# A change to a kernel

A Trainium2 kernel in raw Bass. Each change is traced through the code before it is run; then its result is given, and at the end why.

## The inputs

From the reference program:

~~~python
D_MODEL = 1024
BATCH = 1
SEQ = 512
DEPTH = 1
HEAD_DIM = 64
BLOCK = 128
RMS_EPS = 1e-6
SUBLN_EPS = 1e-5
A_HEADS = 4
A_QK = A_HEADS * 2 * HEAD_DIM
A_WIDTH = A_HEADS * 2 * HEAD_DIM
B_HEADS = 8
B_KV_HEADS = 2
B_GROUP = B_HEADS // B_KV_HEADS
B_WIDTH = B_HEADS * HEAD_DIM
B_KV = B_KV_HEADS * HEAD_DIM
WINDOW = 128
C_HEADS = 8
C_WIDTH = C_HEADS * HEAD_DIM
N_BRANCH = 3
SPLITS = (A_QK, A_QK, A_WIDTH, A_WIDTH,
          B_WIDTH, B_KV, B_KV, B_WIDTH,
          C_WIDTH, C_WIDTH, C_WIDTH, C_HEADS, C_WIDTH,
          N_BRANCH * D_MODEL)
D_IN = sum(SPLITS)
D_MIX = D_MODEL
RG_WIDTH = 3 * D_MIX // 8
HG_WIDTH = 3 * D_MIX // 8
SC_WIDTH = D_MIX - RG_WIDTH - HG_WIDTH
RG_HEADS = RG_WIDTH // HEAD_DIM
HG_HEADS = HG_WIDTH // HEAD_DIM
RG_CONV = 4
SC_CONV = 3
FFN_CONV = 3
RG_C = 8.0
HG_CHUNK = 64
D_FF = 2816
PLE_DIM = 256
EPS = 1e-6
N_PROJ = sum(PROJ_SIZES)
PROJ_SPLITS = [int(s) for s in np.cumsum(PROJ_SIZES)[:-1]]
_drawn_inputs = setup_inputs
def setup_inputs(seed=0):
    out = dict(first_inputs(seed))
    for name, value in second_inputs(seed + 1).items():
        if name != "x":
            out[name + "_2"] = value
    return out
def setup_inputs(seed=0):
    import zlib
    import numpy as np
    out = dict(_drawn_inputs(seed))
    spreads = {}
    factors = {'b_forget': 4.293,
     'lambda_k1': 5.141,
     'lambda_q2': 5.392,
     'subln_gain': 3.149,
     'sinks': 5.693,
     'rg_b_r_2': 23.66,
     'rg_b_i_2': 8.0,
     'mix_out_gain_2': 4.162,
     'norm_ffn_gain_2': 4.993,
     'final_norm_gain_2': 8.078}
    for name, (base, spread) in spreads.items():
        noise = np.random.default_rng([zlib.crc32(name.encode()), seed]).standard_normal(out[name].shape)
        drawn = base * np.exp(spread * noise) if base else spread * noise
        out[name] = __import__('jax').numpy.asarray(drawn.astype(out[name].dtype))
    for name, factor in factors.items():
        out[name] = (out[name] * factor).astype(out[name].dtype)
    return out
~~~

## The kernel

This version passes the check below. Parts that the changes do not touch are left out, as marked.

~~~python
import math
from contextlib import ExitStack
import numpy as np
import concourse.bass as bass
from concourse import mybir
F32 = mybir.dt.float32
F32R = mybir.dt.float32r
U8 = mybir.dt.uint8
ALU = mybir.AluOpType
ACT = mybir.ActivationFunctionType
P = 128
T = 512
H = T // 2
KD = 8
BLK = 4
# ... lines 16 to 21 left out
WK = [3, 4, 5, 6, 7, 0, 1, 2]
# ... lines 23 to 32 stand in the diff
LAM_INIT = 0.8 - 0.6 * math.exp(-0.3 * 0)
# ... lines 34 to 40 left out
    at = 0
# ... lines 42 to 48 left out
NVEC = _vec_table()
# ... lines 50 to 63 stand in the diff
    tm("win", KC, 4)
# ... lines 65 to 83 left out
    for c in (GA, GB):
        for t in range(4):
            fm("win", c + P * t)
    for i, (d, n) in enumerate(TURN):
# ... lines 88 to 95 stand in the diff
    units.append([("wo", 7, P * d, P) for d in range(2)])
# ... lines 97 to 108 left out
    for d in range(NFIRST, 8):
        units.append([("wout", k, P * d, P) for k in WK])
# ... lines 111 to 119 stand in the diff
        fm("ple_g", P * d)
    return [u[i:i + n] for u in units for n in [len(u) if u[-1][3] < P else BLK] for i in range(0, len(u), n)]
# ... lines 122 to 126 left out
class Plan:
    def __init__(self):
        self.steps = []
# ... lines 130 to 136 stand in the diff
                self.load_of[p, x] = n
                if x == "A12":
# ... lines 139 to 147 left out
        for n, _ in self.units:
            self.last_load.append(max([-1 if n is None else n, *self.last_load[-1:]]))
        self.bank, self.before, self.holder, self.turn = {}, {}, {}, {}
# ... lines 151 to 155 left out
    def add(self, *step):
        self.steps.append(step)
    def take(self, ring, tile):
        banks = {"main": (0, 1, 2, 3), "first2": (0, 1), "last2": (2, 3), "ups": (0, 1, 2), "S": (), "Y": (7,), "m3": (0, 1, 2), "x5": (3, 4, 5, 6, 7),
                 "x4": (3, 4), "all": (0, 1, 2, 3, 4, 5, 6, 7)}[ring]
        if ring == "S":
            banks = self.score_banks
        if ring in ("S", "main", "first2", "last2", "ups"):
            self.hold(min(banks, key=lambda b: self.held.get(b, -1)), tile)
            return
        n = self.turn.get(ring, 0)
        self.turn[ring] = n + 1
        self.hold(banks[n % len(banks)], tile)
    def take_any(self, tile, keep=False):
        bank = min((b for b in range(8) if b not in self.kept), key=lambda b: self.held.get(b, -1))
# ... lines 171 to 177 left out
    def hold(self, bank, tile):
        self.bank[tile] = bank
        self.before[tile] = self.holder.get(bank)
        self.clock += 1
        self.held[bank] = self.clock
        self.holder[bank] = tile
# ... lines 184 to 188 left out
        u, _, begins, _ = self.where[mat, k, col]
        if begins:
            self.split_to(u + LOOK)
    def proj(self, tile, mat, col, ks=range(KD), start=True, stop=True, between=None):
        for i, k in enumerate(ks):
            self.enter(mat, k, col)
            self.add("proj", tile, mat, col, k, start and i == 0, stop and i == len(ks) - 1, i == len(ks) - 1)
            if between:
                between(i)
    def tile(self, ring, tile, mat="win", between=None):
        self.take(ring, tile)
        self.proj(tile, mat, COLUMN[tile[0]] + P * tile[1], between=between)
    def step(self):
        self.advance(self.background)
# ... lines 203 to 218 left out
    def pipeline(self, groups):
# ... lines 220 to 223 left out
        for i in range(0, n + 6, 2):
# ... lines 225 to 256 left out
                        self.add("pre", *u)
# ... lines 258 to 264 stand in the diff
    def turns(self, units):
        kind, _, j = units[0]
# ... lines 267 to 277 left out
    def stages(self):
        add, take = self.add, self.take
# ... lines 280 to 295 left out
        self.tile("S", ("qC", 0))
# ... lines 297 to 300 left out
        self.tile("S", ("qC", 1))
# ... lines 302 to 312 left out
        for half, ms in ((0, (2, 3, 0, 1)), (1, range(4))):
# ... lines 314 to 372 left out
        for d in range(3):
# ... lines 374 to 390 stand in the diff
            elif i >= 10 and i % 2 == 0:
# ... lines 392 to 394 left out
            add("up_out", n, d)
# ... lines 396 to 402 stand in the diff
            self.proj(("wo", d), "wo", P * d, range(7), stop=False)
# ... lines 404 to 411 left out
    def second(self, add, take):
        tick, take, release = self.tick, self.take_any, self.release
        def tile(name, t, between=None):
            take((name, t), keep=True)
            self.proj((name, t), "win2", COLUMN[name] + P * t, between=between)
        def tile_out(name, t, between=None):
# ... lines 418 to 526 left out
        for j in range(NPAIR):
            for half in range(2):
                take(("ffn", half, j))
                self.proj(("ffn", half, j), "ffn_up", 2816 * half + P * j)
                if j == 0 and half == 0:
                    take(("norm3",))
# ... lines 533 to 543 stand in the diff
            add("pp_out", d)
# ... lines 545 to 563 left out
        half_tile(1, 7)
# ... lines 565 to 570 stand in the diff
    def head_norms(self, groups):
# ... lines 572 to 584 left out
        add, take, release = self.add, self.take_any, self.release
# ... lines 586 to 600 left out
        for ps in ((0,), (1, 2)):
# ... lines 602 to 632 left out
        add = self.add
# ... lines 634 to 647 left out
        self.handles, self.points = handles, points
        self.count, self.made = {}, {}
    def up(self, name, *points, by=1):
        self.count[name] = self.count.get(name, 0) + by
        for p in points:
            self.made[p] = (name, self.count[name])
        return self.handles.get(name), by
    def at(self, *point):
        if self.points is None:
            return None, 1
        name, value = self.points.get(point, (None, 1))
        return self.handles.get(name), value
    def last(self, name):
        return self.handles.get(name), self.count[name]
class Engine:
    def __init__(self, do):
        self.do, self.passed = do, {}
    def wait_ge(self, handle, value):
        if handle is not None and self.passed.get(handle.name, 0) < value:
            self.passed[handle.name] = value
            self.do.wait_ge(handle, value)
# ... lines 669 to 674 left out
def build(nc, wall, xT, pT, vec, cst, cu8, rgw, out):
    plan = Plan()
    where, units, bank, before = plan.where, plan.units, plan.bank, plan.before
# ... lines 678 to 701 left out
    with ExitStack() as ctx:
        base = 16512
        place = {}
        def tensor_at(name, shape, dt, off):
            return nc.alloc_sbuf_tensor_at(name, shape, dt, offset=off)
# ... lines 707 to 715 left out
        def like(name, of, cols=T, dt=F32, skip=0):
            return tensor_at(name, [P, cols], dt, place[of] + skip)
# ... lines 718 to 721 left out
        whi = [ar(f"whi{i}", BLK * P + 8, F32R) for i in range(NS)]
        wlo = [ar(f"wlo{i}", BLK * P + 8, F32R) for i in range(NS)]
# ... lines 724 to 726 left out
        SM = ar("sm", 96)
        HH = ar("HH", KD * T, F32R)
        HL = ar("HL", KD * T, F32R)
        arena = ar.p
        ident, ones, bdones = (CST[:, 128 * i:128 * i + 128] for i in range(3))
        DC, DA, DB = CST[:, 384:896], CST[:, 896:1408], CST[:, 1408:1664]
# ... lines 733 to 736 left out
        eps6, eps5, one = SM[:, 0:1], SM[:, 1:2], SM[:, 2:3]
# ... lines 738 to 744 left out
        X = tensor_at("X", [P, KD * T], F32, arena)
        xk = [X[:, T * k:T * k + T] for k in range(KD)]
        hh = [HH[:, T * k:T * k + T] for k in range(KD)]
        hl = [HL[:, T * k:T * k + T] for k in range(KD)]
# ... lines 749 to 765 left out
# ... lines 766 to 775 stand in the diff
# ... lines 776 to 804 left out
        ST = a2("ST", 6 * T)
# ... lines 806 to 821 left out
        a3 = Area(arena + 4 * KD * T)
        FH = [a3(f"fh{j}", T, F32R)[:, :] for j in range(NPAIR)]
        FL = [a3(f"fl{j}", T, F32R)[:, :] for j in range(NPAIR)]
# ... lines 825 to 831 stand in the diff
# ... lines 832 to 834 left out
        t4 = [a4(f"t4{i}", T)[:, :] for i in range(4)]
# ... lines 836 to 839 left out
        def ps(*tile):
            return pb[bank[tile]][:, :]
# ... lines 842 to 867 left out
        def up(name, *points):
            return book.up(name, *points)
        def landing(name, *points):
            return book.up(name, *points, by=16)
        def at(*point):
            return book.at(*point)
        def last(name):
            return book.last(name)
# ... lines 876 to 879 left out
        def tensor(pe):
            def free(tile):
                if before[tile] is not None:
                    pe.wait_ge(*at("empty", before[tile]))
# ... lines 884 to 889 left out
            def proj(tile, mat, col, k, start, stop, ends):
                if tile[0] == "up":
                    n = tile[1].upper()
                    xh, xl, his, los = ([yhi[n, t] for t in range(4)], [ylo[n, t] for t in range(4)], "y_hi" + n,
                                        "y_lo" + n)
                else:
                    xh, xl, his, los = operands.get(tile[0], (hh, hl, "x_hi", "x_lo"))
                u, o, _, end = where[mat, k, col]
                hi, lo, b = whi[u % NS][:, o:o + P], wlo[u % NS][:, o:o + P], ps(*tile)
                if start:
                    free(tile)
# ... lines 901 to 910 stand in the diff
                pe.wait_ge(*at("warm"))
                for _ in range(WARM):
                    pe.do.matmul(pb[7][:, :], HH[:, 0:P], HH[:, 0:T], start=True, stop=True)
# ... lines 914 to 944 stand in the diff
                    for m in range(4):
                        i = pe.do.matmul(ps("kC", m), w[u % NS][:, P * m:P * m + P], x[k], start=start, stop=stop)
                        if stop and m < 3:
                            i.then_inc(*up("proj", ("full", ("kC", m))))
# ... lines 949 to 1010 left out
                    i = pe.do.matmul(ps("sums")[0:8, P * m:P * m + P], CQ[:, 8 * m:8 * m + 8], ident, start=True,
                                     stop=True)
# ... lines 1013 to 1061 left out
            def values(kind, h, i):
                n = width(kind, i) // P
                us = {"C": [("C", h - 1, i), ("C", h, i)], "A": [("A", h, i)], "B": [("B", h - 4, i), ("B", h, i)]}[kind]
                y = ("y" + kind, h if kind == "A" else h // 2 if kind == "C" else h % 4)
                if i == 0:
                    free(y)
                pe.wait_ge(*at({"C": "vC", "A": "vA", "B": "vB"}[kind], 3))
                pe.wait_ge(*at("pt", us[-1]))
                for j in range(n):
                    for kd, hd, _ in us:
                        slot, at_col = plan.slot_of[kd, hd, i]
                        pt = PTr[slot][:, at_col + P * j:at_col + P * j + P]
                        if kd == "C":
                            r = 64 * (hd % 2)
                            o, w = ps(*y)[r:r + 64, P * i:P * i + P], vC[j][:, 64 * hd:64 * hd + 64]
                        elif kd == "A":
                            o, w = ps(*y)[:, P * i:P * i + P], vA[j][:, P * hd:P * hd + P]
                        else:
                            r = 64 * (hd // 4)
                            at_key = P * (max(i - 1, 0) + j) + r
                            o, w = ps(*y)[r:r + 64, P * i:P * i + P], vB[:, at_key:at_key + 64]
                        z = pe.do.matmul(o, w, pt, start=j == 0, stop=j == n - 1)
                z.then_inc(*up("valued", *[("values", u) for u in us], *[("full", y)] * (i == 3)))
# ... lines 1085 to 1200 left out
            def half_tile(half, d):
                c = slice(H * half, H * half + H)
                b = ps("pg", d, half)[:, 0:H]
                free(("pg", d, half))
                for k in range(KD):
                    u, o, _, _ = where["ple_g", k, P * d]
                    hi, lo = whi[u % NS][:, o:o + P], wlo[u % NS][:, o:o + P]
# ... lines 1208 to 1214 left out
                z.then_inc(*up("proj", ("full", ("pg", d, half))))
            def last_sums(half):
# ... lines 1217 to 1219 left out
                pe.wait_ge(*at("sum4"))
# ... lines 1221 to 1226 stand in the diff
            follow({"begin": begin, "product7": product7, "proj": proj, "kC": kc_tiles, "norm1": first_sums,
# ... lines 1228 to 1236 left out
        def scalar(a):
# ... lines 1238 to 1242 left out
            def split(u):
                load, factor = units[u]
                if load is not None:
                    n = int(plan.offset[load + 1] - plan.offset[load])
# ... lines 1247 to 1261 stand in the diff
                if x == "A11":
                    a.wait_ge(*at("product7", p, x))
                    if p:
                        a.wait_ge(*at("u3", p - 1))
                    a.do.activation(U7, b, ACT.Copy).then_inc(*up("a_c7", ("v0", p)))
                elif x == "A12":
                    a.wait_ge(*at("product7", p, x))
# ... lines 1269 to 1354 left out
                a.wait_ge(*at("full", tile))
# ... lines 1356 to 1362 left out
            def values(kind, h, i):
                if kind == "A" and i == 3:
                    a.wait_ge(*at("yA_raw", h))
                    if h >= 3:
                        a.wait_ge(*at("yA", h - 3))
                    a.do.activation(Wr[h % 3], qA[h], ACT.Square).then_inc(*up("a_gate", ("ya_square", h)))
# ... lines 1369 to 1382 left out
                a.do.activation(th, ps(name, t), ACT.Tanh, scale=0.5).then_inc(*up("a_gate", ("tanh", name, t)))
# ... lines 1384 to 1574 left out
            def product(j):
                a.wait_ge(*at("product", j))
                a.do.activation(FH[j], cv[(3 * j + 2) % 6], ACT.Copy).then_inc(*up("xhi", ("f_hi", j)))
# ... lines 1578 to 1584 stand in the diff
                a.wait_ge(*at("full", ("pp", d)))
                a.do.activation(PP[d], ps("pp", d), ACT.Copy).then_inc(
                    *up("a_out", ("pp", d), ("empty", ("pp", d))))
            def embed(d, half):
# ... lines 1589 to 1600 stand in the diff
                a.wait_ge(*at("embedded", d, half))
                if d < 6:
                    if d > 2:
                        a.wait_ge(*at("sum4_step", d - 2))
                    a.do.activation(acc4 if d == 0 else sq4[(d - 1) % 2], xk[d], ACT.Square).then_inc(
                        *up("a_norm", ("sq4", d)))
                    a.do.activation(PP[d], xk[d], ACT.Copy, scale=vecs("final2", d)).then_inc(
# ... lines 1608 to 1612 left out
            def last_square(d):
# ... lines 1614 to 1616 left out
            def half_out(half):
# ... lines 1618 to 1626 left out
            follow({"begin": begin, "split": split, "t_sums": t_sums, "product7": product7, "first": first, "square": square,
# ... lines 1628 to 1634 left out
                    "far_scores": far_scores, "bv_out": bv_out, "rg_gate": rg_gate, "rg_decay": rg_decay,
# ... lines 1636 to 1642 stand in the diff
            def add(dst, x, y, *points, name="v_out"):
                v.do.tensor_tensor(dst, x, y, ALU.add).then_inc(*up(name, *points))
            def affine(dst, x, s1, s2, op0, op1, *points, name="v_small"):
                if op1 is None:
                    v.do.tensor_scalar(dst, x, s1, None, op0).then_inc(*up(name, *points))
                else:
                    v.do.tensor_scalar(dst, x, s1, s2, op0, op1).then_inc(*up(name, *points))
# ... lines 1650 to 1669 left out
            def split(u):
# ... lines 1671 to 1679 stand in the diff
                    if p:
                        v.wait_ge(*at("wlo", plan.unit_of[p - 1, "S4"]))
                    weights("S1", arrived["A21"], arrived["A22"], ALU.add)
                    v.wait_ge(*at("raw", plan.load_of[p, "A11"]))
# ... lines 1684 to 1690 stand in the diff
                    weights("S3", arrived["A11"], arrived["A21"], ALU.subtract)
# ... lines 1692 to 1716 stand in the diff
                step(x12, x22, x12, ALU.subtract)
# ... lines 1718 to 1725 stand in the diff
                    v.wait_ge(*at("product7", p, x))
                    v.do.tensor_tensor(dst, ps("acc", p, acc)[:, 0:H], y, ALU.add).then_inc(*up("v_c7", *points))
                if x == "S2":
                    v.wait_ge(*at("v0", p))
# ... lines 1730 to 1733 left out
                elif x == "S3":
                    v.wait_ge(*at(*gm_free[two]))
                    v.wait_ge(*last("v_c7"))
                    from_bank(g2[:, H:T], "d", W7)
                    from_bank(g2[:, 0:H], "d", U7, ("u3", p), ("empty", ("acc", p, "d")))
                    v.wait_ge(*last("v_c7"))
                    from_bank(g2[:, 0:H], "e", g2[:, 0:H], ("c21", p), ("empty", ("acc", p, "e")))
# ... lines 1741 to 1746 stand in the diff
# ... lines 1747 to 1794 left out
                mul(fx, ps("sums")[0:8, :], rst[0:8, :], ("empty", ("sums",)), name="v_small")
# ... lines 1796 to 1868 left out
            def values(kind, h, i):
                if i == 3:
                    g = h if kind == "A" else h // 2 if kind == "C" else h % 4
                    v.wait_ge(*at("full", ("y" + kind, g)))
                    v.do.tensor_copy(yout[kind][g], ps("y" + kind, g)).then_inc(
                        *up("v_gate", ("y%s_raw" % kind, g), ("empty", ("y" + kind, g)),
                            *[("y" + kind, g)] * (kind != "A")))
# ... lines 1876 to 1882 left out
                fused(th, th, 1.0, ps(name, t), ALU.add, ALU.mult, ("empty", (name, t)), name="v_gate")
# ... lines 1884 to 1914 left out
                fused(g, g, 1.0, ps("up", n, d), ALU.add, ALU.mult, ("empty", ("up", n, d)), name="v_up")
# ... lines 1916 to 2152 left out
                mul(z[:, 16:16 + T], ps("ffn", half, j), rff, ("empty", ("ffn", half, j)), name="v_conv")
# ... lines 2154 to 2162 left out
            def product(j):
# ... lines 2164 to 2167 left out
            def p_in():
                v.wait_ge(*at("p"))
                v.wait_ge(*at("p_hi", 0))
                v.do.tensor_tensor(PL[:, :], PR[:, :], PH[:, :].bitcast(F32), ALU.subtract).then_inc(
# ... lines 2172 to 2188 stand in the diff
                    return
# ... lines 2190 to 2192 left out
                v.wait_ge(*last("v_gate"))
# ... lines 2194 to 2198 left out
            def last_square(d):
# ... lines 2200 to 2202 left out
            def half_out(half):
# ... lines 2204 to 2209 stand in the diff
                        v.wait_ge(*at("x_final", d))
# ... lines 2211 to 2223 left out
        def pool(g):
            def lower(lo, x, hi, name, point):
                g.do.tensor_tensor(lo, x, hi.bitcast(F32), ALU.subtract).then_inc(*up(name, point))
            def split(u):
                load, factor = units[u]
# ... lines 2229 to 2231 left out
                    g.wait_ge(*at("raw", load))
# ... lines 2233 to 2245 stand in the diff
                for r in (0, 64):
# ... lines 2247 to 2290 left out
            def residual(k):
                g.wait_ge(*at("x_gain", k))
                g.do.tensor_tensor(xk[k], xk[k], r1, ALU.mult).then_inc(*up("g_res", ("x_res", k)))
            def head_out(k):
                if not 3 <= k < 6:
                    g.wait_ge(*at("mix_hi", k))
                    lower(mixl[k], third(U3, k) if k < 3 else scy[k - 6], mixh[k], "g_lo", ("mix_lo", k))
# ... lines 2298 to 2304 stand in the diff
                c = slice(H * half, H * half + H)
                g.wait_ge(*at("rs4", half))
                for d in LAST_POOL[half]:
                    g.wait_ge(*at("x_final", d))
                    g.do.tensor_tensor(PP[d][:, c], PP[d][:, c], rs4[:, c], ALU.mult).then_inc(
# ... lines 2310 to 2316 stand in the diff
                if n is not None:
# ... lines 2318 to 2426 left out
def kernel(**inputs):
# ... lines 2428 to 2434 left out
    win = g["w_in"][0].copy()
# ... lines 2436 to 2466 left out
    for n, a in arrays.items():
        arrays[n] = _np.ascontiguousarray(a)
        aps.append(nc.dram_tensor(f"in_{n}", a.shape, _mybir.dt.from_np(a.dtype), kind="ExternalInput").ap())
# ... lines 2470 to 2473 left out
~~~

## The check

Each version is built for the chip and then run in the instruction-level simulator with its race detector on. The run must end, and the outputs must be finite and agree with the reference within bounds. A version can fail by a data race, a semaphore race, a deadlock, NaN or inf, wrong values, a read of memory that it has not written, or a refusal by the build. The simulator fills memory that was never written with NaN and refuses most reads of bytes that still belong to an earlier tile.

## Change 1, to the kernel above

~~~diff
--- before.py
+++ after.py
@@ -23,10 +23,11 @@
 NFIRST = 5
 NPAIR = 22
 NR, NS, LOOK = 5, 6, 5
-WARM = 8
+WARM, KEEP = 8, 9
 BRANCH = {"c": 2, "a": 0, "b": 1}
 TURN = [(d, n) for d in range(8) for n in "cab"]
 PAIRS = [tuple((d, BRANCH[n]) for d, n in TURN[i:i + 2]) for i in range(10, 24, 2)]
+NGATE = len(PAIRS)
 FACTORS = ("A11", "A22", "S2", "S1", "S3", "A12", "S4")
 LAST_POOL = (1, 3, 5), (3, 5)
 LNEXP, EXPTANH = "natural_log_exp_and_others", "exp_and_others"
@@ -50,14 +51,18 @@
 def gm_col(d, j):
     return GM + 1024 * j + P * d
 def quarters(p):
-    one, two = (gm_col(*x) for x in PAIRS[p])
-    return {"A11": (one, 0), "A22": (two, 4), "A21": (two, 0), "A12": (one, 4)}
+    if p < NGATE:
+        mat, (one, two) = "win", (gm_col(*x) for x in PAIRS[p])
+    else:
+        mat, one, two = "ffn_dn", 2 * P * (p - NGATE), 2 * P * (p - NGATE) + P
+    return {"A11": (mat, one, 0), "A22": (mat, two, 4), "A21": (mat, two, 0), "A12": (mat, one, 4)}
 def plan_units():
     units = []
     def fm(name, col, width=P, nk=KD):
         units.append([(name, k, col, width) for k in range(nk)])
-    def fm4(col, k0):
-        units.append([("win", k, col, P) for k in range(k0, k0 + 4)])
+    def fm4(p):
+        for mat, col, k0 in quarters(p).values():
+            units.append([(mat, k, col, P) for k in range(k0, k0 + 4)])
     def tm(name, col, nb):
         for k in range(KD):
             units.append([(name, k, col + P * e, P) for e in range(nb)])
@@ -88,8 +93,7 @@
         if i == 9:
             fm("win", gm_col(d, BRANCH[n]))
         elif i >= 10 and i % 2 == 0:
-            for col, k0 in quarters((i - 10) // 2).values():
-                fm4(col, k0)
+            fm4((i - 10) // 2)
         units.append([("up_" + n, k, P * d, P) for k in range(4)])
     for d in range(2):
         fm("wo", P * d, nk=7)
@@ -111,9 +115,13 @@
     for j in range(NPAIR):
         fm("ffn_up", P * j)
         fm("ffn_up", 2816 + P * j)
-    for d in range(8):
-        for k in range(0, NPAIR, 8):
-            units.append([("ffn_dn", kk, P * d, P) for kk in range(k, min(k + 8, NPAIR))])
+    for q in range(4):
+        if q:
+            fm4(NGATE + q)
+        for d in (2 * q, 2 * q + 1):
+            units.append([("ffn_dn", k, P * d, P) for k in range(8, NPAIR)])
+        if q == 0:
+            fm4(NGATE)
     units.append([("ple_p", k, P * d, P) for d in range(4) for k in range(2)])
     units.append([("ple_p", k, P * d, P) for d in range(4, 8) for k in range(2)])
     for d in range(8):
@@ -130,7 +138,7 @@
         self.loads = plan_units()
         self.offset = np.concatenate([[0], np.cumsum([sum(b[3] for b in u) for u in self.loads])])
         self.where, self.units, self.unit_of, self.load_of, self.last_load = {}, [], {}, {}, []
-        quarter_of = {("win", k0, col): (p, x) for p in range(len(PAIRS)) for x, (col, k0) in quarters(p).items()}
+        quarter_of = {(mat, k0, col): (p, x) for p in range(NGATE + 4) for x, (mat, col, k0) in quarters(p).items()}
         for n, blocks in enumerate(self.loads):
             if blocks[0][:3] in quarter_of:
                 p, x = quarter_of[blocks[0][:3]]
@@ -258,7 +266,8 @@
             yield
     def pair(self, p):
         for i, x in enumerate("abcde"):
-            self.hold(3 + i, ("acc", p, x))
+            if p < NGATE:
+                self.hold(3 + i, ("acc", p, x))
         for x in FACTORS:
             self.split_to(self.unit_of[p, x] + LOOK)
             self.add("product7", p, x)
@@ -374,17 +383,17 @@
             for j in range(3):
                 gm(d, j)
                 if (d, j) == (1, 1):
-                    add("t_sums", 0)
+                    add("t_sums", 0, 0)
         for t in range(4):
             gate("gateA", "yA", t)
             if t == 2:
-                add("t_sums", 1)
+                add("t_sums", 0, 1)
         for t in range(4):
             gate("gateB", "yB", t)
         while self.background:
             self.step()
         add("rg_const")
-        add("t_sums", 2)
+        add("t_sums", 0, 2)
         for i, (d, n) in enumerate(TURN):
             if i == 9:
                 gm(d, BRANCH[n])
@@ -396,7 +405,7 @@
             if n == "b":
                 add("merged", d)
                 if d == 0:
-                    add("t_sums", 3)
+                    add("t_sums", 0, 3)
         add("x_again")
         for d in range(2):
             take("main", ("wo", d))
@@ -533,11 +542,29 @@
                     add("norm3")
                 add("conv", half, j)
                 add("swish" if half == 0 else "product", j)
-        add("p_in")
-        for d in range(8):
-            take(("down", d))
-            self.proj(("down", d), "ffn_dn", P * d, range(NPAIR))
-            add("down_out", d)
+        for kp in range(4):
+            add("t_sums", 1, kp)
+        def h4(i):
+            if i % 2 and i < 12:
+                add("h4", i // 2)
+        for q in range(4):
+            one, two = 2 * q, 2 * q + 1
+            for i, t in enumerate((("down", one), ("down", two), ("dn", q, "ab"), ("dn", q, "cd"))):
+                self.hold(4 * (q % 2) + i, t)
+            if q:
+                self.pair(NGATE + q)
+            self.proj(("down", one), "ffn_dn", P * one, range(8, NPAIR), start=q == 0, stop=q > 0,
+                      between=h4 if q == 3 else None)
+            if q:
+                add("down_out", one)
+            self.proj(("down", two), "ffn_dn", P * two, range(8, NPAIR), start=q == 0, stop=q > 0)
+            if q == 0:
+                self.pair(NGATE)
+                add("down_out", one)
+                add("p_in")
+            add("down_out", two)
+        for d in (6, 7):
+            add("h4", d)
         for d in range(8):
             take(("pp", d))
             self.proj(("pp", d), "ple_p", P * d, range(2))
@@ -565,6 +592,7 @@
         add("embed", 7, 1)
         add("last_square", 7)
         take(("norm4", 1))
+        take(("keep",))
         add("half_sums", 1)
         add("half_out", 1)
         add("end")
@@ -766,10 +794,17 @@
         TH7, TL7 = ([like(f"t7{n}{kp}", t_places[kp][x], 2 * T, F32R)[:, :] for kp in range(4)]
                     for x, n in enumerate("hl"))
         TS7 = [like(f"t7s{kp}", t_places[kp][1], 2 * T)[:, :] for kp in range(4)]
+        TH8, TL8 = ([like(f"t8{n}{kp}", x, 2 * T, F32R, skip=8 * T * kp)[:, :] for kp in range(4)]
+                    for x, n in (("HH", "h"), ("HL", "l")))
+        TS8 = [like(f"t8s{kp}", "HL", 2 * T, skip=8 * T * kp)[:, :] for kp in range(4)]
         S7 = {"S1": like("s7a", "cst", T, skip=384 * 4)[:, :], "S2": like("s7b", "cst", T, skip=896 * 4)[:, :],
               "S3": like("s7c", "PT1")[:, :]}
         S7["S4"] = S7["S1"]
+        S8 = {**S7, "S3": tensor_at("s8c", [P, T], F32, 223104)[:, :]}
         U7, W7 = like("u7", "cst", H, skip=1408 * 4)[:, :], like("w7", "W0", H)[:, :]
+        W8 = tensor_at("w8", [P, H], F32, 225152)[:, :]
+        def sums_at(p):
+            return S7 if p < NGATE else S8
         T_AT = {"S1": 0, "S3": 1, "A22": 2, "S2": 3}
         MH = tensor_at("MH", [P, KD * T], F32R, work0)
         ML = tensor_at("ML", [P, KD * T], F32R, work0 + 4 * KD * T)
@@ -825,7 +860,7 @@
         ffn_work = a3.p
         zf = [a3(f"zf{i}", T + 16) for i in range(4)]
         cv = [a3(f"cv{i}", T)[:, :] for i in range(6)]
-        assert a3.p <= 227264
+        assert a3.p <= 223104
         PR = tensor_at("PR", [P, 2 * T], F32, ffn_work)
         PH = tensor_at("PH", [P, 2 * T], F32R, ffn_work + 8 * T)
         PL = tensor_at("PL", [P, 2 * T], F32R, ffn_work + 16 * T)
@@ -901,10 +936,11 @@
                 pe.wait_ge(*at("whi", u))
                 pe.wait_ge(*at(his, k))
                 pe.wait_ge(*at(los, k))
-                pe.do.matmul(b, hi, xh[k], start=start, stop=False)
-                pe.do.matmul(b, hi, xl[k], start=False, stop=False)
+                pe.do.matmul(b, hi, xh[k], start=start, stop=False, skip_group_check=tile[0] == "down")
+                pe.do.matmul(b, hi, xl[k], start=False, stop=False, skip_group_check=tile[0] == "down")
                 pe.wait_ge(*at("wlo", u))
-                m = pe.do.matmul(b, lo, xh[k], start=False, stop=stop)
+                m = pe.do.matmul(b, lo, xh[k], start=False, stop=stop, skip_group_check=tile[0] == "down")
+                ends = ends and tile not in (("down", 0), ("down", 1))
                 if end or ends:
                     m.then_inc(*up("proj", *[("used", u)] * end, *[("full", tile)] * ends))
             def begin():
@@ -914,31 +950,47 @@
             def product7(p, x):
                 u = plan.unit_of[p, x]
                 hi, lo = whi[u % NS], wlo[u % NS]
-                acc = {"A11": "a", "A22": "e", "S2": "b", "S1": "c", "S3": "d", "A12": "a", "S4": "b"}[x]
-                b = ps("acc", p, acc)[:, 0:H]
-                if x == "A12":
-                    pe.wait_ge(*at("v0", p))
-                elif x == "S4":
-                    pe.wait_ge(*at("u2", p))
+                later = []
+                if p < NGATE:
+                    g, (xhs, xls), (ths, tls) = 0, (hh, hl), (TH7, TL7)
+                    acc = {"A11": "a", "A22": "e", "S2": "b", "S1": "c", "S3": "d", "A12": "a", "S4": "b"}[x]
+                    b, starts = ps("acc", p, acc)[:, 0:H], x != "A12"
+                    if x == "A12":
+                        pe.wait_ge(*at("v0", p))
+                    elif x == "S4":
+                        pe.wait_ge(*at("u2", p))
+                    else:
+                        free(("acc", p, acc))
                 else:
-                    free(("acc", p, acc))
+                    g, (xhs, xls), (ths, tls), q = 1, (FH, FL), (TH8, TL8), p - NGATE
+                    tile, half = {"A11": (("dn", q, "ab"), 0), "S2": (("dn", q, "ab"), 1), "S1": (("dn", q, "cd"), 0),
+                                  "S3": (("dn", q, "cd"), 1), "A12": (("down", 2 * q), 0), "S4": (("down", 2 * q), 1),
+                                  "A22": (("down", 2 * q + 1), 0)}[x]
+                    b, starts = ps(*tile)[:, H * half:H * half + H], half == 0 and (q > 0 or tile[0] == "dn")
+                    if starts:
+                        free(tile)
+                    if q == 0 and x in ("S4", "A22"):
+                        later = [("full", tile)]
                 pe.wait_ge(*at("whi", u))
                 pe.wait_ge(*at("wlo", u))
                 for k in range(4):
                     if x in T_AT:
-                        pe.wait_ge(*at("t_hi", k))
-                        pe.wait_ge(*at("t_lo", k))
+                        pe.wait_ge(*at("t_hi", g, k))
+                        pe.wait_ge(*at("t_lo", g, k))
                         c = slice(H * T_AT[x], H * T_AT[x] + H)
-                        xh, xl = TH7[k][:, c], TL7[k][:, c]
+                        xh, xl = ths[k][:, c], tls[k][:, c]
                     else:
                         n, c = (k if x == "A11" else k + 4), (slice(H, T) if x == "S4" else slice(0, H))
-                        xh, xl = hh[n][:, c], hl[n][:, c]
+                        xh, xl = xhs[n][:, c], xls[n][:, c]
+                        if g:
+                            pe.wait_ge(*at("f_hi", n))
+                            pe.wait_ge(*at("f_lo", n))
                     w = slice(P * k, P * k + P)
-                    begins = k == 0 and x != "A12"
+                    begins = k == 0 and starts
                     pe.do.matmul(b, hi[:, w], xh, start=begins, stop=False, skip_group_check=True)
                     pe.do.matmul(b, hi[:, w], xl, start=False, stop=False, skip_group_check=True)
                     m = pe.do.matmul(b, lo[:, w], xh, start=False, stop=k == 3, skip_group_check=True)
-                m.then_inc(*up("product", ("used", u), ("product7", p, x)))
+                m.then_inc(*up("product", ("used", u), ("product7", p, x), *later))
             def kc_tiles(k):
                 u = where["win", k, KC][0]
                 def term(w, x, start, stop):
@@ -1221,6 +1273,10 @@
                 pe.do.matmul(b, ones, acc4[:, c], start=True, stop=False)
                 pe.wait_ge(*at("sq67", 6, half))
                 pe.do.matmul(b, ones, sq4[0][:, c], start=False, stop=False)
+                if half:
+                    free(("keep",))
+                    for _ in range(KEEP):
+                        pe.do.matmul(ps("keep"), HH[:, 0:P], HH[:, 0:T], start=True, stop=True)
                 pe.wait_ge(*at("sq67", 7, half))
                 pe.do.matmul(b, ones, sq4[1][:, c], start=False, stop=True).then_inc(
                     *up("summed", ("full", ("norm4", half))))
@@ -1247,15 +1303,17 @@
                     x = raw[load % NR][:, 0:n]
                     a.wait_ge(*at("raw", load))
                 else:
-                    n, x = T, S7[factor[1]]
+                    n, x = T, sums_at(factor[0])[factor[1]]
                     a.wait_ge(*at("s7", *factor))
                 if u >= NS:
                     a.wait_ge(*at("used", u - NS))
                 a.do.activation(whi[u % NS][:, 0:n], x, ACT.Copy).then_inc(*up("whi", ("whi", u)))
-            def t_sums(kp):
-                a.wait_ge(*at("t_raw", kp))
-                a.do.activation(TH7[kp], TS7[kp], ACT.Copy).then_inc(*up("a_t7", ("t_hi", kp)))
+            def t_sums(g, kp):
+                a.wait_ge(*at("t_raw", g, kp))
+                a.do.activation((TH7, TH8)[g][kp], (TS7, TS8)[g][kp], ACT.Copy).then_inc(*up("a_t7", ("t_hi", g, kp)))
             def product7(p, x):
+                if p >= NGATE:
+                    return
                 one, two = PAIRS[p]
                 g1, g2 = (GMs[(3 * d + j) % 9] for d, j in PAIRS[p])
                 b = ps("acc", p, "a")[:, 0:H]
@@ -1578,7 +1636,8 @@
             def p_in():
                 a.wait_ge(*at("p"))
                 a.do.activation(PH[:, :], PR[:, :], ACT.Copy).then_inc(*up("xhi", ("p_hi", 0), ("p_hi", 1)))
-            def down_out(d):
+            def h4(d):
+                a.wait_ge(*at("product7", NGATE + 3, "S3"))
                 a.wait_ge(*at("x_down", d))
                 a.do.activation(hh[d], xk[d], ACT.Copy).then_inc(*up("xhi", ("h4_hi", d)))
             def pp_out(d):
@@ -1589,12 +1648,17 @@
                 c = slice(0, T) if d < 6 else slice(H * half, H * half + H)
                 n = d if d < 6 else 2 * half + d
                 y = t4[n % 4][:, 0:c.stop - c.start]
-                a.wait_ge(*at("full", ("pg", d, half)))
-                if n >= 4:
+                if (d, half) != (7, 1):
+                    a.wait_ge(*at("full", ("pg", d, half)))
+                if n >= 4 and (d, half) != (7, 1):
                     a.wait_ge(*at("embedded", *((n - 4, 0) if n - 4 < 6 else ((n - 4) % 2 + 6, (n - 10) // 2))))
                 if (d, half) == (7, 1):
-                    a.do.activation(y, ps("pg", d, half)[:, 0:H], ACT.Exp, scale=-1.0).then_inc(
-                        *up("a_gate", ("pg_exp",), ("empty", ("pg", d, half))))
+                    a.wait_ge(*at("pg_bounded"))
+                    a.do.activation(y, y, ACT.Exp, scale=-1.0).then_inc(*up("a_gate"))
+                    a.wait_ge(*last("a_gate"))
+                    a.do.activation(y, y, ACT.Ln, bias=one).then_inc(*up("a_gate"))
+                    a.wait_ge(*last("a_gate"))
+                    a.do.activation(y, y, ACT.Exp, scale=-1.0).then_inc(*up("a_gate", ("pg_gate",)))
                     return
                 a.do.activation(y, ps("pg", d, half)[:, 0:c.stop - c.start], ACT.Tanh, scale=0.5).then_inc(
                     *up("a_gate", ("pg_tanh", d, half), ("empty", ("pg", d, half))))
@@ -1636,7 +1700,7 @@
                     "rg_root": rg_root, "residual": residual, "bg_out": bg_out, "ag_out": ag_out, "cb_out": cb_out,
                     "squares_b": squares_b, "square_a": square_a, "head_sums": head_sums, "head_out": head_out,
                     "wout_out": wout_out, "norm3": norm3, "swish": swish, "product": product, "p_in": p_in,
-                    "down_out": down_out, "pp_out": pp_out, "embed": embed, "last_square": last_square, "half_out": half_out})
+                    "h4": h4, "pp_out": pp_out, "embed": embed, "last_square": last_square, "half_out": half_out})
         def vector(v):
             def mul(dst, x, y, *points, name="v_out"):
                 v.do.tensor_tensor(dst, x, y, ALU.mult).then_inc(*up(name, *points))
@@ -1671,9 +1735,10 @@
                 if units[u][1] is None:
                     return
                 p, x = units[u][1]
+                sums = sums_at(p)
                 arrived = {y: raw[plan.load_of[p, y] % NR][:, 0:T] for y in ("A11", "A12", "A21", "A22")}
                 def weights(name, one, two, op):
-                    v.do.tensor_tensor(S7[name], one, two, op).then_inc(*up("v_s7", ("s7", p, name)))
+                    v.do.tensor_tensor(sums[name], one, two, op).then_inc(*up("v_s7", ("s7", p, name)))
                 if x == "S2":
                     for y in ("A22", "A21"):
                         v.wait_ge(*at("raw", plan.load_of[p, y]))
@@ -1684,7 +1749,7 @@
                     if p:
                         v.wait_ge(*at("wlo", plan.unit_of[p - 1, "S2"]))
                     v.wait_ge(*at("s7", p, "S1"))
-                    weights("S2", S7["S1"], arrived["A11"], ALU.subtract)
+                    weights("S2", sums["S1"], arrived["A11"], ALU.subtract)
                 elif x == "S3":
                     if p:
                         v.wait_ge(*at("wlo", plan.unit_of[p - 1, "S3"]))
@@ -1692,25 +1757,29 @@
                 elif x == "A12":
                     w = plan.unit_of[p, "S3"]
                     v.wait_ge(*at("whi", w))
-                    v.do.tensor_tensor(wlo[w % NS][:, 0:T], S7["S3"], whi[w % NS][:, 0:T].bitcast(F32),
+                    v.do.tensor_tensor(wlo[w % NS][:, 0:T], sums["S3"], whi[w % NS][:, 0:T].bitcast(F32),
                                        ALU.subtract).then_inc(*up("v_lo", ("wlo", w)))
                 elif x == "S4":
                     v.wait_ge(*at("raw", plan.load_of[p, "A12"]))
                     v.wait_ge(*at("wlo", plan.unit_of[p, "S1"]))
-                    weights("S4", arrived["A12"], S7["S2"], ALU.subtract)
-            def t_sums(kp):
-                x11, x12, x21, x22 = (TS7[kp][:, H * i:H * i + H] for i in range(4))
+                    weights("S4", arrived["A12"], sums["S2"], ALU.subtract)
+            def t_sums(g, kp):
+                ts, (xhs, xls) = (TS7, TS8)[g][kp], ((hh, hl), (FH, FL))[g]
+                x11, x12, x21, x22 = (ts[:, H * i:H * i + H] for i in range(4))
                 def step(dst, one, two, op, *points):
                     v.do.tensor_tensor(dst, one, two, op).then_inc(*up("v_t7", *points))
-                v.wait_ge(*at("values", *[("C", 7, 3), ("A", 3, 3), ("B", 7, 3), ("B", 7, 3)][kp:kp + 1]))
-                if kp == 2:
-                    v.wait_ge(*at("yA", 3))
-                elif kp == 3:
-                    v.wait_ge(*at("y_loB", 3))
+                if g:
+                    v.wait_ge(*at("full", ("ffn", 1, NPAIR - 1)))
+                else:
+                    v.wait_ge(*at("values", *[("C", 7, 3), ("A", 3, 3), ("B", 7, 3), ("B", 7, 3)][kp:kp + 1]))
+                    if kp == 2:
+                        v.wait_ge(*at("yA", 3))
+                    elif kp == 3:
+                        v.wait_ge(*at("y_loB", 3))
                 for i, n in enumerate((kp, kp + 4)):
-                    v.wait_ge(*at("x_lo", n))
-                    v.wait_ge(*at("x_hi", n))
-                    step(TS7[kp][:, T * i:T * i + T], hh[n].bitcast(F32), hl[n].bitcast(F32), ALU.add)
+                    v.wait_ge(*at(("x_lo", "f_lo")[g], n))
+                    v.wait_ge(*at(("x_hi", "f_hi")[g], n))
+                    step(ts[:, T * i:T * i + T], xhs[n][:, :].bitcast(F32), xls[n][:, :].bitcast(F32), ALU.add)
                 v.wait_ge(*last("v_t7"))
                 step(x11, x12, x11, ALU.subtract)
                 v.wait_ge(*last("v_t7"))
@@ -1718,8 +1787,10 @@
                 v.wait_ge(*last("v_t7"))
                 step(x22, x22, x11, ALU.subtract)
                 v.wait_ge(*last("v_t7"))
-                step(x21, x21, x22, ALU.subtract, ("t_raw", kp))
+                step(x21, x21, x22, ALU.subtract, ("t_raw", g, kp))
             def product7(p, x):
+                if p >= NGATE:
+                    return product8(p, x)
                 one, two = PAIRS[p]
                 g1, g2 = (GMs[(3 * d + j) % 9] for d, j in PAIRS[p])
                 def from_bank(dst, acc, y, *points):
@@ -1741,6 +1812,29 @@
                 elif x == "S4":
                     v.wait_ge(*at(*gm_free[one]))
                     from_bank(g1[:, H:T], "b", W7, ("c12", p), ("empty", ("acc", p, "b")))
+            def product8(p, x):
+                q = p - NGATE
+                x1, x2, left, right = xk[2 * q], xk[2 * q + 1], slice(0, H), slice(H, T)
+                def plus(dst, one, two, *points):
+                    v.do.tensor_tensor(dst, one, two, ALU.add).then_inc(*up("v_c7", *points))
+                if x == "S2":
+                    v.wait_ge(*at("product7", p, "S2"))
+                    v.wait_ge(*last("v_c7"))
+                    v.do.tensor_copy(U7, ps("dn", q, "ab")[:, left]).then_inc(*up("v_c7"))
+                    v.wait_ge(*last("v_c7"))
+                    plus(U7, ps("dn", q, "ab")[:, right], U7)
+                    plus(x1[:, left], ps("dn", q, "ab")[:, left], x1[:, left], ("empty", ("dn", q, "ab")))
+                elif x == "S3":
+                    v.wait_ge(*at("product7", p, "S3"))
+                    v.wait_ge(*last("v_c7"))
+                    plus(W8, ps("dn", q, "cd")[:, left], U7)
+                    plus(x2[:, left], x2[:, left], U7)
+                    v.wait_ge(*last("v_c7"))
+                    plus(x1[:, right], x1[:, right], W8)
+                    plus(x2[:, right], x2[:, right], W8)
+                    v.wait_ge(*last("v_c7"))
+                    plus(x2[:, left], ps("dn", q, "cd")[:, right], x2[:, left])
+                    plus(x2[:, right], ps("dn", q, "cd")[:, right], x2[:, right], ("empty", ("dn", q, "cd")), ("sums8", q))
             def lam_dots():
                 lv = VEC["lam_vec"][0]
                 v.wait_ge(*at("vec"))
@@ -2172,17 +2266,14 @@
                     *up("v_lo", ("p_lo", 0), ("p_lo", 1)))
             def down_out(d):
                 v.wait_ge(*at("full", ("down", d)))
+                v.wait_ge(*at("sums8", d // 2))
                 add(xk[d], ps("down", d), xk[d], ("x_down", d), ("empty", ("down", d)))
             def embed(d, half):
                 c = slice(0, T) if d < 6 else slice(H * half, H * half + H)
                 n = d if d < 6 else 2 * half + d
                 y = t4[n % 4][:, 0:c.stop - c.start]
                 if (d, half) == (7, 1):
-                    v.wait_ge(*at("pg_exp"))
-                    affine(y, y, 1.0, None, ALU.add, None, name="v_gate")
-                    v.wait_ge(*last("v_gate"))
-                    v.do.reciprocal(y, y).then_inc(*up("v_gate"))
-                    v.wait_ge(*last("v_gate"))
+                    v.wait_ge(*at("pg_gate"))
                     mul(y, y, PP[7][:, c], name="v_gate")
                     v.wait_ge(*last("v_gate"))
                     add(xk[7][:, c], y, xk[7][:, c], ("embedded", 7, 1), name="v_gate")
@@ -2204,6 +2295,10 @@
                 c, r = slice(H * half, H * half + H), ps("norm4", half)[:, 0:H]
                 v.wait_ge(*at("rs4_bank", half))
                 for d in range(KD):
+                    if (d, half) == (3, 0):
+                        v.wait_ge(*at("full", ("pg", 7, 1)))
+                        affine(t4[9 % 4][:, 0:H], ps("pg", 7, 1)[:, 0:H], -44.0, None, ALU.max, None, ("pg_bounded",),
+                               ("empty", ("pg", 7, 1)), name="v_gate")
                     if d > 5:
                         fused(PP[d][:, c], xk[d][:, c], vecs("final2", d), r, ALU.mult, ALU.mult, ("final", d, half))
                     elif d not in LAST_POOL[half]:
@@ -2233,13 +2328,13 @@
                 elif factor[1] == "S3":
                     return
                 else:
-                    n, x = T, S7[factor[1]]
+                    n, x = T, sums_at(factor[0])[factor[1]]
                     g.wait_ge(*at("s7", *factor))
                 g.wait_ge(*at("whi", u))
                 lower(wlo[u % NS][:, 0:n], x, whi[u % NS][:, 0:n], "wlo", ("wlo", u))
-            def t_sums(kp):
-                g.wait_ge(*at("t_hi", kp))
-                lower(TL7[kp], TS7[kp], TH7[kp], "g_t7", ("t_lo", kp))
+            def t_sums(i, kp):
+                g.wait_ge(*at("t_hi", i, kp))
+                lower((TL7, TL8)[i][kp], (TS7, TS8)[i][kp], (TH7, TH8)[i][kp], "g_t7", ("t_lo", i, kp))
             def begin():
                 g.do.memset(AQ[:, :].bitcast(F32), 1.0).then_inc(*up("g_set", ("decay_ones",)))
                 g.wait_ge(*at("decay_zeros"))
@@ -2298,7 +2393,7 @@
             def product(j):
                 g.wait_ge(*at("f_hi", j))
                 lower(FL[j], cv[(3 * j + 2) % 6], FH[j], "g_lo", ("f_lo", j))
-            def down_out(d):
+            def h4(d):
                 g.wait_ge(*at("h4_hi", d))
                 lower(hl[d], xk[d], hh[d], "g_lo", ("h4_lo", d))
             def half_out(half):
@@ -2310,7 +2405,7 @@
                         *up("g_res", ("final", d, half)))
             follow({"begin": begin, "split": split, "t_sums": t_sums, "parts": parts, "x_norm": x_norm, "gate_out": gate_out, "masks_in": masks_in, "begin2": begin2,
                     "norms2": norms2, "level": level, "cv_out": cv_out, "residual": residual,
-                    "head_out": head_out, "product": product, "down_out": down_out, "half_out": half_out})
+                    "head_out": head_out, "product": product, "h4": h4, "half_out": half_out})
         def sync(s):
             freed = {}
             for u, (n, factor) in enumerate(units):
~~~

### Trace

1. Diff in order.
   - Constants: `KEEP` and `NGATE` (7 pairs) are added.
   - `quarters` also serves `ffn_dn`; `fm4` takes a pair number.
   - Loads: for q = 0..3, `ffn_dn` rows 0..7 become quarter units and rows 8..21 stay plain. Pair 7's quarters come after its plain units, those of pairs 8..10 before.
   - `t_sums` gains a group index. The down stage holds banks `4 * (q % 2) + i`; `h4` replaces the scalar and pool `down_out`.
   - Buffers: TH8 on HH, TL8 and TS8 on HL, S8 "S3" at 223104, W8 at 225152, with a lower `a3` assert.
   - PE: `product7` accumulates in `down` and `dn` banks; nine `keep` matmuls are added in `last_sums(1)`.
   - Scalar: the final gate becomes Exp, Ln, Exp. Vector: `product8` and a clamp in `half_out(0)`.

2. Space of the new buffers. TH8[kp] is 2*512*4 = 4096 bytes at skip 8*512*kp = 4096*kp, so four fill 16384 bytes, exactly HH; the same holds for HL. S8 "S3" takes 223104..225152 and W8 225152..226176, under the old bound 227264. The assert `a3.p <= 223104` rests on `arena`, whose sum is in left-out lines; the total cannot be formed.

3. Does `t_sums(1, kp)` overwrite HH or HL while ffn_up still reads them? Vector waits `("full", ("ffn", 1, NPAIR - 1))`, the last ffn_up tile, and the Trainium skill's TensorE page states that matmuls complete in program order, so all earlier reads are done. Vector then writes TS8, scalar TH8 after `t_raw`, and pool turns TS8 into TL8 in place after `t_hi`, so after scalar's read. The inputs FH[kp], FH[kp+4] and the FL halves are waited for as `f_hi` and `f_lo`. Each dependent step has `last("v_t7")` before it. Closed.

4. Is HH rewritten by `h4` too soon? Users of TH8 are the factors in `T_AT`: S1, S3, A22, S2. In FACTORS order S3 is the last of them, and `h4` waits `("product7", NGATE + 3, "S3")`; A12 and S4 read FH. Pool writes hl[d] after `h4_hi`. The trips: `range(8, 22)` gives i = 0..13, odd i below 12 give d = 0..5, whose `down_out` steps for q = 0..2 precede them; d = 6, 7 come after `down_out(7)`. No cycle.

5. PSUM flags, q = 0. Banks 0 and 1 hold down 0 and 1; 2 and 3 hold ab and cd. The plain rows start both down banks over 512 columns. A11 starts ab's left half and S2 follows without start: the bank's bits were cleared by A11 and S2's columns are clear, so S2 overwrites. S1 and S3 do likewise in cd. A12 and A22 add to the left halves of down 0 and 1, and S4 to the right half of down 0. `full` is moved: `later` puts it on S4 for down 0 and on A22 for down 1, and `ends` is suppressed for those two tiles. The last writer of each bank signals.

6. q = 1 (banks 4..7), with q = 3 alike. A22 starts down 3's left half; its right half has no product, but its bits are clear, so the first plain row overwrites there and adds on the left. A12 starts down 2, S4 overwrites the right half, and plain rows add. `free` is called for every start; at q = 2 the banks wait for `empty` from `down_out` and `product8` of q = 0. The PSUM page's rule of bits cleared per bank supports each case.

7. Does the algebra hold? With P1 = A11, P6 = S2, P5 = S1, P7 = S3: U7 = P1+P6. x1 left gets P1 plus A12's bank part. W8 = U7+P5 goes to x1 right, with S4 from the bank. x2 left gets U7+P7 plus A22's product; `x21 - x22` gives the negated sum, so addition is right. x2 right gets W8+P7. All four quarters match the seven-product scheme.

8. Hazards in `product8`. S2 waits the PE's S2 product, which follows A11. The copy to U7 is followed by `last("v_c7")`, and S3 begins with another. W8 is complete before its two reads, and a third wait precedes the second adds to x2. `down_out` waits `sums8`, the last `v_c7` count. Each add has at most one PSUM input. U7's older users on scalar and vector belong to pairs below 7.

9. Two pairs now adjoin: 7 and 8 have no unit between them. Can slots deadlock? Taking pair 7's seven factor units as base..base+6 in FACTORS order (the builder of that list is partly left out), S2 of pair 8 is base+9, split before `product7(7, "S3")`. Vector there waits for wlo of base+6, whose whi waits `used` of base+0, a finished product. Scalar's base+9 waits base+3, S1, which PE can run. Raw slots: A21 of pair 8 is load n+6 on slot n+1, whose A22 is consumed by S1 earlier; A12 takes A21's slot, consumed by S3. No cycle in the printed lines; the sync engine's `freed` lines are left out.

10. S8 "S1" and "S2" share CST masks with S7, guarded by `wlo` of pair p-1, including 6 to 7. "S3" leaves PT1, which gives it space outside the bounded `a3`. Whether the second layer still uses those masks is in left-out lines.

11. Final gate. Vector's clamp writes t4[1], and n = 2+7 = 9 gives the same tile. Its previous user is n = 5; vector itself reads that in `embed(5, 0)`, so the removed scalar wait on `embedded` is covered by vector's `last("v_gate")` waits in the later `embed` steps and `pg_bounded`. exp(44) is about 1.29e19, finite; ln of 1 plus it is 44, and exp of its negative is the sigmoid. Each scalar step after the first waits `last("a_gate")`; `one` is SM's column. `empty` for pg(7,1) moved to the clamp, which reads that bank last.

12. Can the clamp's wait in `half_out(0)` block? It needs PE's `half_tile(1, 7)`, which needs h4, weights and an older bank. The step order around it is left out; no printed line makes that tile wait on the rest of `half_out(0)`.

13. `keep` takes the least recently held bank, not norm4(1)'s, which was just held, and `free` orders it. HH was written by `h4` and already read by ple_g. Its own start touches only its bank, so the open norm4 group stands.

14. No fault is met in the printed lines. The riskiest new access is the reuse of HH and HL for TH8 and TL8, closed by the `full` wait before and the S3 wait in `h4`; the residue is the left-out space sum and sync lines. The forecast is a pass.

Verdict before the run: it passes the check (chance of passing: 77 in 100).

### Result

The version passed the check. It also gave the right result on a Trainium2 chip.

## Why change 1 passed

A near version failed with a data race:

~~~text
PsumBankConflict: PSUM bank conflict (core 0): Activation READ(pb2) and the earlier PE WRITE(pb2) both use PSUM bank 2, partitions 0-31, and nothing orders them: the earlier instruction is PE instruction #5294 and engine Activation is only synchronized with PE instructions through #5275.
Prior Instruction I-14301 :  PE Matmult out=[dt.float32@pb2_set+256:[[512, 128], [1, 256]]] in=[dt.float32r@t8h2_154_set+768:[[1024, 128], [1, 256]], dt.float32r@whi4_58_set+256:[[520, 128], [1, 128]]] start_tensor_calc=False stop_tensor_calc=False tile_size=(128, 128) tile_position=(0, 0) 
[cut]
~~~

From that version to this one (the hunks that bear on the fault; 9 others are left out):

~~~diff
--- before.py
+++ after.py
@@ -1314,8 +1314,4 @@
             def product7(p, x):
                 if p >= NGATE:
-                    if x == "A11":
-                        a.wait_ge(*at("product7", p, x))
-                        a.wait_ge(*at("u3", p - 1))
-                        a.do.activation(U7, ps("dn", p - NGATE, "ab")[:, 0:H], ACT.Copy).then_inc(*up("a_c7", ("v0", p)))
                     return
                 one, two = PAIRS[p]
@@ -1818,18 +1819,18 @@
                     v.do.tensor_tensor(dst, one, two, ALU.add).then_inc(*up("v_c7", *points))
                 if x == "S2":
-                    v.wait_ge(*at("v0", p))
                     v.wait_ge(*at("product7", p, "S2"))
+                    v.wait_ge(*last("v_c7"))
+                    v.do.tensor_copy(U7, ps("dn", q, "ab")[:, left]).then_inc(*up("v_c7"))
+                    v.wait_ge(*last("v_c7"))
                     plus(U7, ps("dn", q, "ab")[:, right], U7)
                     plus(x1[:, left], ps("dn", q, "ab")[:, left], x1[:, left], ("empty", ("dn", q, "ab")))
-                elif x == "S1":
-                    v.wait_ge(*at("product7", p, "S1"))
+                elif x == "S3":
+                    v.wait_ge(*at("product7", p, "S3"))
                     v.wait_ge(*last("v_c7"))
                     plus(W8, ps("dn", q, "cd")[:, left], U7)
-                    plus(x2[:, left], x2[:, left], U7, ("u3", p))
+                    plus(x2[:, left], x2[:, left], U7)
                     v.wait_ge(*last("v_c7"))
                     plus(x1[:, right], x1[:, right], W8)
                     plus(x2[:, right], x2[:, right], W8)
-                elif x == "S3":
-                    v.wait_ge(*at("product7", p, "S3"))
                     v.wait_ge(*last("v_c7"))
                     plus(x2[:, left], ps("dn", q, "cd")[:, right], x2[:, left])
~~~

The easiest place to break is the read of a seven-product partial sum while PE still writes the other half of that bank. A11 and S2 share `("dn", q, "ab")`; S1 and S3 share `("dn", q, "cd")`. The rule is the PSUM skill page's: two engines must not access one bank and quadrant at once, even at disjoint columns; the message enforces it.

In the near version, scalar waited for A11's product and for `("u3", p - 1)`, which is raised by vector for the pair before and does not cover S2, then ran `a.do.activation(U7, ps("dn", p - NGATE, "ab")[:, 0:H], ACT.Copy)`. The message's write is S2: pb2 from column 256, with `t8h2` at 768 = 256 * 3, and `T_AT` gives S2 the 3. Counting back, 5275 ends A11, 5276 to 5287 are A22, and 5294 is S2's seventh matmul.

This version reads "ab" on vector only after `v.wait_ge(*at("product7", p, "S2"))`, the bank's last writer. "cd" has the same shape: the near version's vector read it after S1 with S3 still to come (not run as far as that); here all "cd" reads follow `v.wait_ge(*at("product7", p, "S3"))`. The next start in either bank waits in `free(tile)` for "empty", which the last read raises.

The trace in hindsight. The forecast was right. Step 8 decided it: it placed the vector reads after the S2 product and found the waits between adds. It argued from data only and never asked whether PE still writes the other half of the bank; step 14 then named the HH and HL reuse as riskiest, not this. Step 2's space total, step 9's sync lines, step 10's masks and step 12's step order rested on left-out lines; the passing run settles them for the simulator, and the correct chip result agrees.

To carry over. When two partial products share a PSUM bank in separate column halves, check that each read by another engine waits for the bank's last PE write, not only for the half it reads, or that PE waits for that read before its next write to the bank.
